# A change to a kernel

A Trainium2 kernel in raw Bass. Each change is traced through the code before it is run; then its result is given, and at the end why.

## The inputs

From the reference program:

~~~python
D_MODEL = 1024
BATCH = 1
SEQ = 512
DEPTH = 2
CHUNK = 64
RMS_EPS = 1e-6
DN_WIDTH = D_MODEL // 2
DN_DHEAD = 128
DN_HEADS = DN_WIDTH // DN_DHEAD
DN_CONV = 4
SA_WIDTH = D_MODEL // 4
SA_DHEAD = 64
SA_HEADS = SA_WIDTH // SA_DHEAD
SA_DKV = SA_DHEAD
IDX_HEADS = 4
IDX_DHEAD = 64
IDX_TOPK_MAX = 256
Q_BLOCK = 128
HG_WIDTH = D_MODEL // 4
HG_DHEAD = 64
HG_HEADS = HG_WIDTH // HG_DHEAD
D_MIX = DN_WIDTH + SA_WIDTH + HG_WIDTH
D_FF = 2816
FFN_CONV = 3
SPLIT_SIZES = (DN_WIDTH, DN_WIDTH, DN_WIDTH, DN_WIDTH, DN_HEADS, DN_HEADS,
               SA_WIDTH, SA_DKV, SA_DKV, IDX_HEADS * IDX_DHEAD, IDX_DHEAD, IDX_HEADS,
               HG_WIDTH, HG_WIDTH, HG_WIDTH, HG_WIDTH)
D_IN = sum(SPLIT_SIZES)
SPLIT_POINTS = tuple(int(p) for p in np.cumsum(SPLIT_SIZES)[:-1])
HEAD_DIM = 64
LRU_WIDTH = D_MODEL // 2
LRU_BLOCKS = LRU_WIDTH // HEAD_DIM
SB_HEADS = D_MODEL // 256
FOX_HEADS = D_MODEL // 256
SB_WIDTH = SB_HEADS * HEAD_DIM
CONV_WIDTH = 4
LRU_C = 8.0
def setup_inputs(seed=0):
    out = dict(first_inputs(seed))
    for name, value in second_inputs(seed + 1).items():
        if name != "x":
            out[name + "_2"] = value
    return out
def setup_inputs(seed=0):
    import zlib
    import numpy as np
    out = dict(_drawn_inputs(seed))
    spreads = {}
    factors = {'hg_lb': 7.337,
     'hg_norm': 2.996,
     'b_fgate_2': 34.216,
     'conv_b_2': 2.889,
     'b_rgate_2': 57.214,
     'b_igate_2': 32.888,
     'g_qk_2': 3.513}
    for name, (base, spread) in spreads.items():
        noise = np.random.default_rng([zlib.crc32(name.encode()), seed]).standard_normal(out[name].shape)
        drawn = base * np.exp(spread * noise) if base else spread * noise
        out[name] = __import__('jax').numpy.asarray(drawn.astype(out[name].dtype))
    for name, factor in factors.items():
        out[name] = (out[name] * factor).astype(out[name].dtype)
    return out
~~~

## The kernel

This version passes the check below. Parts that the changes do not touch are left out, as marked.

~~~python
from contextlib import ExitStack
import math
import numpy as np
import concourse.bass as bass
from concourse import mybir
ALU = mybir.AluOpType
ACT = mybir.ActivationFunctionType
F32 = mybir.dt.float32
FR = mybir.dt.float32r
U32 = mybir.dt.uint32
AX = mybir.AxisListType.X
ENGINES = ("pe", "act", "dve", "pool", "sp")
# ... lines 13 to 40 left out
class Window:
# ... lines 42 to 49 left out
    def add(self, a, b, active):
# ... lines 51 to 57 left out
        self.mode, self.loaded, self.moving, self.ends, self.last, self.floor = None, {}, {}, {}, 0.0, floor
# ... lines 59 to 90 left out
        self.sem, self.by, self.load, self.rests, self.n = None, 0, None, False, None
    def then_inc(self, sem, n):
        if n:
            value = self.queue.program.value
            value[sem] = value.get(sem, 0) + n
            self.sem, self.by = sem, n
            return sem, value[sem]
class Queue:
    def __init__(self, program, lane, eng):
        self.program, self.eng, self.sem, self.waits = program, eng, f"{lane}_{eng}", []
    def wait_ge(self, *pairs):
        self.waits += flat(list(pairs))
    def put(self, issue, cost, tables=None):
        s = Step(self, issue, self.waits, cost, tables)
        s.section = self.program.section
        self.waits = []
        self.program.steps.append(s)
        return s
# ... lines 109 to 112 left out
    def matmul(self, out, lhsT, rhs, **kw):
        records, n, m = 1 if lhsT.dtype == FR else 2, width(rhs), width(lhsT)
        s = self.put(lambda e: e.matmul(out, lhsT, rhs, **kw), records * max(records * n, 2 * m) / 2.4)
        s.tile, s.records, s.size = tile_of(lhsT, out), records, n
        s.out, s.stop = out, kw["stop"]
        return s
# ... lines 119 to 123 left out
    def activation(self, out, x, func, **kw):
        tables = (kw.pop("table"),) if "table" in kw else TABLES.get(func)
        kw = {k: v for k, v in kw.items() if v is not None}
        cost = 60 + 0.88 * width(out) + 90 * ("scale" in kw and not isinstance(kw["scale"], float))
        return self.put(lambda e: e.activation(out, x, func, **kw), cost, tables)
    def tensor_tensor(self, out, a, b, op):
        return self.vector(lambda e: e.tensor_tensor(out, a, b, op), width(out))
    def scalar_tensor_tensor(self, out, a, scalar, b, op0, op1, **kw):
        return self.vector(lambda e: e.scalar_tensor_tensor(out, a, scalar, b, op0, op1, **kw), width(out), 185.0 if kw else 125.0)
    def tensor_scalar(self, out, a, s1, s2, op0, *op1):
        return self.vector(lambda e: e.tensor_scalar(out, a, s1, s2, op0, *op1), width(out), 110.0, 0.8)
# ... lines 135 to 146 left out
    def copy_predicated(self, out, mask, data):
        return self.vector(lambda e: e.copy_predicated(out, mask, data), width(out))
# ... lines 149 to 158 left out
        self.pe, self.act, self.dve, self.pool, self.sp = (Queue(program, name, e) for e in ENGINES)
# ... lines 160 to 175 left out
def graph(steps):
    value, made, last = {}, {}, {}
# ... lines 178 to 182 left out
        last[s.queue] = s
# ... lines 184 to 282 left out
        for sem, value in s.waits:
# ... lines 284 to 287 left out
        for sem, value in need.items():
# ... lines 289 to 295 left out
        self.ap, self.sem, self.free, self.full = ap, sem, [], None
# ... lines 297 to 347 left out
P = 128
S = 512
# ... lines 350 to 357 left out
NEG = -1.0e30
# ... lines 359 to 373 left out
NCONST = _columns(CONST, [("ident", 128), ("ones", 128), ("blk64", 128), ("lt", 128), ("strict", 64), ("tri", 64),
                          ("eye", 64), ("nm1", 64), ("nm1t", 64), ("mb", 160), ("hm", 384), ("half", 2), ("reset", 512)])
CONST2 = {}
NCONST2 = _columns(CONST2, [("past", 128), ("ntri", 128), ("nones", 128), ("later", 128), ("sel", 4)])
def constants():
    i = np.arange(128)
    r, c = i[:, None], i[None, :]
    same = (r // 64) == (c // 64)
    r6, c6 = r % 64, np.arange(64)[None, :]
    a = np.zeros((128, NCONST), np.float32)
    def put(name, m, k=0):
        a[:, CONST[name] + k:CONST[name] + k + m.shape[1]] = m
    put("ident", r == c)
# ... lines 387 to 397 stand in the diff
    for n, b in enumerate((1, 2, 4, 8, 16, 32)):
        put("hm", (r6 // (2 * b) == c6 // (2 * b)) & (c6 // b % 2 == 1) & (r6 // b % 2 == 0), 64 * n)
    put("half", np.concatenate([r < 64, r >= 64], 1))
    put("reset", np.tile(c6 > 0, (128, 8)))
    b2 = np.zeros((128, NCONST2), np.float32)
    def put2(name, m, k=0):
        b2[:, CONST2[name] + k:CONST2[name] + k + m.shape[1]] = m
    put2("past", r < c)
    put2("ntri", -1.0 * (r >= c))
    put2("nones", -np.ones((128, 128)))
    put2("later", NEG * (c > r))
    put2("sel", -1.0 * ((r == np.arange(4)) | (r == 32 + np.arange(4))))
    return a, b2
HALVES = (slice(0, 256), slice(256, 512))
class Memory:
    def __init__(self, nc, ctx, A):
# ... lines 414 to 426 left out
        self.spinner = self.program.spinner = self.ones = self.place("spinner", [P, P], FR)
        self.program.zeros = self.place("zeros", [P, 32], FR)
        self.same64 = self.place("same64", [P, P], FR)
# ... lines 430 to 432 left out
        for i in range(4):
            t = Slot(self.place(f"tmp{i}", [P, S]))
            t.fr = self.place(f"tmp{i}r", [P, S], FR, self.top - 4 * S)
# ... lines 436 to 440 left out
        self.hh = self.place("hh", [P, NT, S], FR)
        self.hl = self.place("hl", [P, NT, S], FR)
# ... lines 443 to 445 left out
        for i, w in enumerate(self.parts.slots):
            w.hi, w.lo = self.place(f"wh{i}", [P, 1024], FR), self.place(f"wl{i}", [P, 1024], FR)
        at = self.top
        self.ah = self.place("ah", [P, NF, S], FR, at)
        self.al = self.place("al", [P, NF, S], FR, at + NF * S * 4)
        self.gv = Turn([Slot(self.place(f"gv{i}", [P, S], F32, at + 2 * NF * S * 4 + 2048 * i)) for i in range(4)] + [self.acc])
        self.mod_sum = Slot(self.place("mod_sum", [P, S], F32, 229344 - 2048))
        self.high = Slot(self.place("high", [P, S], FR, 229344 - 4096))
        layout1(self, at)
        layout2(self, at)
        self.banks = [Slot(ctx.enter_context(nc.psum_tensor(f"bank{i}", [P, S], F32))) for i in range(8)]
# ... lines 457 to 467 left out
    def place(self, name, shape, dtype=F32, at=None):
        n = (4 * int(np.prod(shape[1:])) + 31) // 32 * 32
        if at is None:
            at = self.top
            self.top += n
        assert at + n <= 229344, (name, at, n)
        return self.nc.alloc_sbuf_tensor_at(name, shape, dtype, offset=at)
    def k(self, name, n=128, i=0):
        at = CONST[name] + i
        return self.con[:, at:at + n]
    def k2(self, name, n=128, i=0):
# ... lines 479 to 486 left out
def chunk(mem, src, cols, parts=None):
    q, r, w = mem.weights, mem.raw.next(), parts or mem.parts.next()
    n = width(src)
    q.sp.wait_ge(r.free)
    landed = q.sp.dma_start(r.ap[:, 0:n], src.rearrange("p k m -> p (k m)")).then_inc(r.sem, 16)
    q.act.wait_ge(landed, w.free)
    w.hi_ready = q.act.activation(w.hi[:, 0:n], r.ap[:, 0:n], ACT.Copy).then_inc(q.act.sem, 1)
    q.dve.wait_ge(w.hi_ready)
    w.lo_ready = q.dve.tensor_tensor(w.lo[:, 0:n], r.ap[:, 0:n], w.hi[:, 0:n].bitcast(F32), ALU.subtract).then_inc(q.dve.sem, 1)
    r.free = [w.lo_ready]
    w.h = w.hi[:, 0:n].rearrange("p (k m) -> p k m", m=cols)
    w.l = w.lo[:, 0:n].rearrange("p (k m) -> p k m", m=cols)
# ... lines 499 to 516 left out
def product(mem, dram, cols, xh, xl, x_ready, bank, chunks=(8,), modulate=False):
# ... lines 518 to 522 left out
        w.free = [done]
# ... lines 524 to 531 left out
        w.free = [w.done]
# ... lines 533 to 540 left out
        w.free = [w.done]
# ... lines 542 to 548 left out
        t.free = [half.free for half in t.half]
# ... lines 550 to 556 left out
        t.free = [squared]
# ... lines 558 to 565 left out
        b.done = q.pe.matmul(b.ap[:, j:j + 1], t.ap[:, P * n:P * n + P], mem.k("ones", 1), start=start and n == 0, stop=stop and j == blocks[-1]).then_inc(q.pe.sem, 1)
    t.free = [b.done]
# ... lines 568 to 576 left out
    b.free = [mean]
# ... lines 578 to 590 left out
    stat.free, to.free, to.laid = [laid], [], laid
# ... lines 592 to 599 left out
    b.free = [s.then_inc(q.pe.sem, 1)]
# ... lines 601 to 606 left out
def normed(mem, gain, shift=None, mod_ready=None):
    used = []
    for i in range(NT):
        mem.h_ready[i] = [None, None]
    for h, c in enumerate(HALVES):
# ... lines 612 to 618 left out
        def parts(i):
            t = ts[i]
            q.act.wait_ge(t.full)
            if shift is None:
                hi = q.act.activation(mem.hh[:, i, c], t.ap[:, :], ACT.Copy).then_inc(q.act.sem, 1)
                q.dve.wait_ge(hi)
                lo = q.dve.tensor_tensor(mem.hl[:, i, c], t.ap[:, :], mem.hh[:, i, c].bitcast(F32), ALU.subtract).then_inc(q.dve.sem, 1)
            else:
                hi = q.act.activation(mem.hh[:, i, c], t.ap[:, :], ACT.Identity, bias=shift(i)).then_inc(q.act.sem, 1)
                q.dve.wait_ge(hi)
                lo = q.dve.scalar_tensor_tensor(mem.hl[:, i, c], t.ap[:, :], shift(i), mem.hh[:, i, c].bitcast(F32), ALU.add, ALU.subtract).then_inc(q.dve.sem, 1)
# ... lines 630 to 634 left out
def post_norm(mem, m, m_ready, gain):
    old = [list(r) for r in mem.x_ready]
    for h, c in enumerate(HALVES):
# ... lines 638 to 643 left out
        def add(i):
# ... lines 645 to 650 left out
        mem.r[h] = half_rstd(mem, h, mem.banks[5])
def start(mem):
    q, A, eps = mem.norm, mem.A, mem.eps
    mem.eps_set = []
# ... lines 655 to 658 left out
    mem.spinner_set = q.act.activation(mem.spinner[:, :], mem.acc.ap[:, 0:P], ACT.Copy).then_inc(q.act.sem, 1)
    mem.acc.free = [mem.spinner_set]
    mem.spinner_set = [mem.spinner_set, q.pool.memset(mem.program.zeros[:, :].bitcast(F32), 0.0).then_inc(q.pool.sem, 1)]
    preload_ln(mem)
    w = mem.weights
    mem.x_ready = [[None, None] for _ in range(NT)]
# ... lines 665 to 673 left out
    mem.small_in = w.sp.dma_start(mem.small[:, :], A["small"]).then_inc("small_in", 16)
    split(mem)
    for h, c in enumerate(HALVES):
        q, acc, tmp, b, blocks = mem.halves[h], mem.acc.half[h], Turn([t.half[h] for t in mem.tmps]), mem.banks[7], (2 * h, 2 * h + 1)
# ... lines 678 to 681 left out
        mem.r[h] = half_rstd(mem, h, b)
# ... lines 683 to 685 left out
    mem.con1_in = mem.weights.sp.dma_start(mem.con[:, 384:], mem.A["con"][:, 384:]).then_inc("con1_in", 16)
    q.act.wait_ge(mem.small_in, mem.h_ready[NT - 1])
    mem.c_ready = q.act.activation(mem.cact[:, :], mem.small[:, 2 * (W1 + W2):2 * (W1 + W2) + 8], ACT.Silu).then_inc(q.act.sem, 1)
# ... lines 689 to 712 left out
    mem.bounds = [[t[:, 16:18], t[:, 18:20], t[:, 20:22]], [t[:, 2:4], t[:, 4:6], t[:, 6:8]]]
    mem.bounds_ready = [rest, minus, least, first]
def up_geglu(mem, l):
    q, bank = mem.ffn, Turn(mem.banks[:5])
    first = together(mem, [mem.A["up1"][l, n] for n in range(3)], mem.banks[0:3])
    for f in range(NF):
# ... lines 719 to 740 left out
        hi = q.act.activation(mem.ah[:, f, :], g.ap[:, :], ACT.Copy).then_inc(q.act.sem, 1)
        q.dve.wait_ge(hi)
        lo = q.dve.tensor_tensor(mem.al[:, f, :], g.ap[:, :], mem.ah[:, f, :].bitcast(F32), ALU.subtract).then_inc(q.dve.sem, 1)
        g.free, v.free = [lo], [s]
        mem.a_ready[f] = [hi, lo]
def up_swiglu(mem, l, j):
    q, bank = mem.ffn, Turn(mem.banks[:5])
    first = together(mem, [mem.A["up2"][l, j, n] for n in range(3)], mem.banks[0:3])
    for f in range(NF):
# ... lines 750 to 754 left out
        g.free = [s]
        q.dve.wait_ge(s, done[1])
        s = q.dve.tensor_tensor(t.ap[:, :], u.ap[:, :], t.ap[:, :], ALU.mult).then_inc(q.dve.sem, 1)
        u.free = [s]
        q.act.wait_ge(s)
        hi = q.act.activation(mem.ah[:, f, :], t.ap[:, :], ACT.Copy).then_inc(q.act.sem, 1)
        q.dve.wait_ge(hi)
        lo = q.dve.tensor_tensor(mem.al[:, f, :], t.ap[:, :], mem.ah[:, f, :].bitcast(F32), ALU.subtract).then_inc(q.dve.sem, 1)
        t.free = [lo]
        mem.a_ready[f] = [hi, lo]
def down(mem, dram, xh, xl, x_ready, chunks, take, halved=1, spare=None, norm=True):
# ... lines 766 to 774 left out
    for h, c in enumerate(HALVES):
        blocks, sums = (2 * h, 2 * h + 1), mem.banks[7]
# ... lines 777 to 799 left out
        b.free = [s]
        m_ready[i] = [s, s] if h is None else [s, None] if h == 0 else [m_ready[i][0], s]
    return take
def add_x(mem, gain, mod_ready, last=False):
# ... lines 804 to 808 left out
        b.free = [s]
# ... lines 810 to 830 left out
        b.free = [done[-1]]
    mem.crow_ready, mem.crow_used = done, []
def modulation_steps(mem):
    q = mem.modulate
    for l in range(DEPTH):
# ... lines 836 to 848 left out
        for j in range(3):
            gain, sc, gt = (mem.dmod[:, l, 2 * j, :], mem.mod[:, l, 24 * j + 8:24 * j + 16],
# ... lines 851 to 894 left out
        w.free = [done]
def transposes(mem, q, b, blocks, wait):
    for n, x in enumerate(blocks):
        q.pe.wait_ge(wait, b.free)
        s = q.pe.transpose(b.ap[0:width(x), P * n:P * n + x.shape[0]], x, mem.k("ident")).then_inc(q.pe.sem, 1 if n == len(blocks) - 1 else 0)
    return s
def sum_squares(mem, q, y, y_ready, ones, b, t):
# ... lines 902 to 905 left out
    hi = q.act.activation(high.ap[:, :], y, ACT.Square).then_inc(q.act.sem, 1)
    q.pool.wait_ge(squared, hi)
    lo = q.pool.tensor_tensor(t.fr[:, :], t.ap[:, :], high.ap[:, :].bitcast(F32), ALU.subtract).then_inc(q.pool.sem, 1)
    q.pe.wait_ge(hi, b.free, mem.spinner_set, mem.same64_set)
    m = q.pe.matmul(b.ap[:, :], ones[:, :], high.ap[:, :], start=True, stop=False).then_inc(q.pe.sem, 1)
    high.free = [m, lo]
    q.pe.wait_ge(lo)
    return q.pe.matmul(b.ap[:, :], ones[:, :], t.fr[:, :], start=False, stop=True).then_inc(q.pe.sem, 1)
def head_rstd(mem, q, y, y_ready, ones, n, b, t):
    summed = sum_squares(mem, q, y, y_ready, ones, b, t)
    q.act.wait_ge(summed)
    log = q.act.activation(t.ap[:, :], b.ap[:, :], ACT.Ln, bias=mem.eps[:, 0:1], scale=1.0 / n, table="natural_log").then_inc(q.act.sem, 1)
    b.free, t.free = [log], []
    q.act.wait_ge(log)
    return q.act.activation(t.ap[:, :], t.ap[:, :], ACT.Exp, scale=-0.5).then_inc(q.act.sem, 1)
def to_mix(mem, q, i, y, y_ready, gain, r, r_ready, t, times=None, times_ready=None):
# ... lines 922 to 928 left out
    hi = q.act.activation(mem.hh[:, i, :], t.ap[:, :], ACT.Copy).then_inc(q.act.sem, 1)
    q.dve.wait_ge(hi)
    lo = q.dve.tensor_tensor(mem.hl[:, i, :], t.ap[:, :], mem.hh[:, i, :].bitcast(F32), ALU.subtract).then_inc(q.dve.sem, 1)
    t.free = [lo]
    mem.mix_ready[i] = [hi, lo]
def run(mem):
    A = mem.A
    mem.modulation = modulation_steps(mem)
    mem.out_done = []
    start(mem)
    for l in range(DEPTH):
        mem.program.section = "first", l
        mixer1(mem, l)
        mem.program.section = None
# ... lines 943 to 967 left out
def finish(mem):
    q = mem.output
    q.sp.wait_ge(mem.out_done)
    q.sp.end()
def layout1(mem, at):
    def put(name, shape, dtype=F32):
        nonlocal at
        t = mem.place(name, shape, dtype, at)
        at += (4 * int(np.prod(shape[1:])) + 31) // 32 * 32
        return t
    first = at
    mem.pairs = []
    for p in range(2):
# ... lines 981 to 989 left out
        v.qk = put(f"dqk{p}", [P, 8, 64])
        v.s = Turn([Slot(put(f"ds{p}{i}", [P, 2, P])) for i in range(2)])
        v.u = Turn([Slot(put(f"du{p}{i}", [P, 2, P])) for i in range(2)])
        if p == 0:
            mem.sz = mem.place("sz", [P, 4, S], F32, k_at)
        mem.pairs.append(v)
# ... lines 996 to 1002 stand in the diff
        w.hi, w.lo = (mem.place(f"w{n}1{i}", [P, 1024], FR, b_at + 8192 * i + 4096 * (n == "l")) for n in "hl")
    mem.av = mem.place("av", [P, 5, 64], F32, at)
    at += 1024
    mem.gs = put("gs", [P, 308])
    mem.qi, mem.ki = put("qi", [P, 4, S]), put("ki", [P, S])
    mem.ysa = mem.qi.rearrange("p (t x) s -> p t x s", x=2)[:, :, 0, :]
    mem.score = [put("b0", [P, P])] + [put(f"score{i}", [P, P * (i + 1)]) for i in range(1, 4)]
    mem.logit = [Slot(put(f"logit{i}", [P, S])) for i in range(2)]
    mem.apt = Slot(put("apt", [P, S]))
    mem.ast = [Slot(put(f"ast{i}", [P, 8])) for i in range(6)]
    mem.hq, mem.hk, mem.hb, mem.hg = (mem.place(n, [P, 2, S], F32, 16512 + 4096 * i) for i, n in enumerate(("hq", "hk", "hb", "hg")))
    mem.hi = put("hi", [P, 4, 256])
    mem.he, mem.ht = mem.acc, Turn([mem.mod_sum, Slot(put("ht", [P, S]))])
    mem.ha, mem.hkd = Slot(put("ha", [P, 8, 64])), Slot(put("hkd", [P, 4, P]))
    mem.hs = Slot(put("hs", [P, 64, 7]))
    mem.hgl = put("hgl", [P, 2, 8])
    assert at <= 229344 - 4096, at
    mem.m_mix = mem.place("m_mix", [P, NT, S], F32, first)
def mixer1(mem, l):
    A, B, tmps = mem.A, mem.banks, mem.tmps
    before = list(mem.x_ready)
    mem.high.free, mem.mod_sum.free = list(mem.crow_used), list(mem.crow_used)
    x_free = normed(mem, lambda i: mem.p1(l, "mix_pre", i))
    parked = [None] * NT
    if l:
        for i in range(NT):
            q = mem.output
            q.sp.wait_ge(mem.x_ready[i])
            parked[i] = q.sp.dma_start(A["out"][:, i, :], mem.x[:, i, :]).then_inc(f"park{i}", 16)
    x_free += parked
    mem.padded = []
    q = mem.lane("padding")
    q.pool.wait_ge(before)
    mem.padded.append(q.pool.memset(mem.qi[:, :, :], 0.0).then_inc(q.pool.sem, 1))
    for v in mem.pairs:
        for u in v.u.slots:
            q.pool.wait_ge(before)
# ... lines 1040 to 1052 left out
        projections.append(done)
        return b, done
    def spread(x, n):
        return x.unsqueeze(2).to_broadcast([x.shape[0], x.shape[1], n])
    def rep(m, n):
        return m.unsqueeze(1).to_broadcast([m.shape[0], n, m.shape[1]])
# ... lines 1059 to 1065 stand in the diff
    def gates():
        q, t = mem.lane("gates"), tmps[0]
        b, done = project(21)
        q.dve.wait_ge(done)
        k1 = q.dve.tensor_copy(mem.ki[0:64, :], b.ap[0:64, :]).then_inc(q.dve.sem, 1)
        q.dve.wait_ge(done)
        k2 = q.dve.tensor_copy(mem.ki[64:128, :], b.ap[0:64, :]).then_inc(q.dve.sem, 1)
        q.dve.wait_ge(done, t.free)
        rows = q.dve.tensor_copy(t.ap[:, :], b.ap[:, :]).then_inc(q.dve.sem, 1)
        b.free = [k1, k2, rows]
        b = B[2]
        turned = transposes(mem, q, b, [t.ap[:, P * j:P * j + P] for j in range(4)], rows)
        t.free = [turned]
        bj = b.ap[:, :].rearrange("p (j x) -> p j x", j=4)[:, :, 64:128]
        dt = rep(mem.p1(l, "dt", 0, 4), 4)
        q.dve.wait_ge(turned)
        wi = q.dve.tensor_scalar(g4["wi"], bj[:, :, 0:4], 0.0625, None, ALU.mult).then_inc(q.dve.sem, 1)
        q.dve.wait_ge(turned, mem.small_in)
        x = q.dve.tensor_tensor(g4["x"], bj[:, :, 8:12], dt, ALU.add).then_inc(q.dve.sem, 1)
        q.act.wait_ge(wi, x)
        s = q.act.activation(g4["beta"], bj[:, :, 4:8], ACT.Exp, scale=-1.0).then_inc(q.act.sem, 1)
        b.free = [wi, x, s]
        q.dve.wait_ge(s)
# ... lines 1089 to 1094 stand in the diff
        s = q.act.activation(G["e"], G["e"], ACT.Exp, scale=-1.0).then_inc(q.act.sem, 1)
        s = log1p(mem, q, G["sp"], G["e"], G["w"], G["z"], [s])
        q.dve.wait_ge(s)
        s = q.dve.scalar_tensor_tensor(G["sp"], G["x"], 0.0, G["sp"], ALU.max, ALU.add).then_inc(q.dve.sem, 1)
        q.act.wait_ge(mem.small_in, before)
# ... lines 1100 to 1109 stand in the diff
            halves.append(q.dve.tensor_scalar(gh[:, 16 * i:16 * i + 16], G["g"], mem.k("half", 1, i), None, ALU.mult).then_inc(q.dve.sem, 1))
        b = B[3]
        q.pe.wait_ge(g, b.free)
        q.pe.matmul(b.ap[:, 0:16], mem.k("lt"), G["g"], start=True, stop=True).then_inc(q.pe.sem, 1)
        q.pe.matmul(b.ap[:, 16:32], mem.k("blk64"), G["g"], start=True, stop=True).then_inc(q.pe.sem, 1)
        q.pe.wait_ge(halves)
        m = q.pe.matmul(b.ap[:, 32:64], mem.k("ones"), gh, start=True, stop=True).then_inc(q.pe.sem, 1)
        q.dve.wait_ge(m)
        sums = q.dve.tensor_copy(mem.gs[:, 128:160], b.ap[:, 0:32]).then_inc(q.dve.sem, 1)
        q.act.wait_ge(m, sums)
        last = q.act.activation(gl, b.ap[:, 32:64], ACT.Exp).then_inc(q.act.sem, 1)
        b.free = [last]
        q.act.wait_ge(sums)
        eg = q.act.activation(G["eG"], G["G"], ACT.Exp).then_inc(q.act.sem, 1)
        q.dve.wait_ge(eg, beta)
        bexp = q.dve.tensor_tensor(G["bexp"], G["eG"], G["beta"], ALU.mult).then_inc(q.dve.sem, 1)
        q.dve.wait_ge(sums)
# ... lines 1127 to 1133 stand in the diff
            for e in range(2):
                u = 4 * kind + 2 * p + e
                b, done = project(u)
                w = lambda k: mem.p1(l, "conv", 12 * k + u)
                y = dst[:, e, :]
                q.act.wait_ge(done)
                s = q.act.activation(y, b.ap[:, :], ACT.Copy, scale=w(3)).then_inc(q.act.sem, 1)
                for k in (2, 1, 0):
                    z = 3 - k
                    q.dve.wait_ge(s)
                    s = q.dve.scalar_tensor_tensor(dst[:, e, z:], b.ap[:, 0:S - z], w(k), dst[:, e, z:], ALU.mult, ALU.add).then_inc(q.dve.sem, 1)
# ... lines 1145 to 1147 left out
                if kind < 2:
                    t, b = in_tmp.next(), prep.next()
                    m = sum_squares(mem, q, y, s, mem.ones, b, t)
# ... lines 1151 to 1154 left out
                    inverse = q.act.activation(t.ap[:, :], t.ap[:, :], ACT.Exp, scale=-0.5, bias=mem.eps[:, 1:2] if kind == 0 else None).then_inc(q.act.sem, 1)
# ... lines 1156 to 1160 left out
    def dn_prepare(p, d, gt):
        q, v = mem.lane(f"dn_prepare{p}"), mem.pairs[p]
        bA, bB, bC, bM, bMT, bV, bK = mem.bA, mem.bB, mem.bC, mem.bM, mem.bMT, mem.bV, mem.bK
        q_ready, k_ready, v_ready = ([d[n, 0], d[n, 1]] for n in range(3))
        r = dict(p=p)
        def chunks(b, lhs, rhs, wait):
            for j in range(4):
                for e in range(2):
                    for h in range(2):
                        at = P * j + 64 * h
# ... lines 1171 to 1189 stand in the diff
            for x in range(2):
# ... lines 1191 to 1212 stand in the diff
        M = q.dve.tensor_tensor(bM.ap[:, :, :], cols(b), bA.ap[:, :, :], ALU.mult).then_inc(q.dve.sem, 1)
        b.free = [M]
        b = prep.next()
        qk = chunks(b, v.k, v.q, [q_ready, k_ready])
        q.dve.wait_ge(qk, decay_b)
        r["qk"] = q.dve.tensor_tensor(v.qk[:, :, :], cols(b), bB.ap[:, :, :], ALU.mult).then_inc(q.dve.sem, 1)
        b.free = [r["qk"]]
        r["q"] = []
        for e, (t, factor) in enumerate(factors):
            q.dve.wait_ge(factor, qk)
# ... lines 1223 to 1226 left out
        for x in range(8):
            for h in range(2):
                r0 = slice(64 * h, 64 * h + 64)
                q.pe.wait_ge(M, b.free)
                m = q.pe.matmul(b.ap[r0, 64 * x:64 * x + 64], bM.ap[r0, x, :], mem.k("ident")[r0, 64 * h:64 * h + 64], start=True, stop=True).then_inc(q.pe.sem, 1)
# ... lines 1232 to 1247 stand in the diff
                    r0 = slice(64 * h, 64 * h + 64)
                    to = b.ap[r0, 32 * x:32 * x + 32]
                    to = to.rearrange("p (c s) -> p c s", s=rhs.shape[-1]) if len(rhs.shape) > 3 else to
                    q.pe.wait_ge(wait, b.free)
                    m = q.pe.matmul(to, lhs[r0, x], rhs[r0, x], start=True, stop=True).then_inc(q.pe.sem, 1)
# ... lines 1253 to 1259 stand in the diff
            some = lambda b: b.ap[:, 0:256].rearrange("p (x c s) -> p x c s", x=8, s=w)
            mx = squares(b, bMT.ap, blocks(X, w, 0), [MT, xs])
            q.dve.wait_ge(mx, cleared)
            ys = q.dve.tensor_tensor(blocks(Y, w, 0), some(b), rep(mem.k("mb", 32, 32 * n), 8).rearrange("p x (c s) -> p x c s", s=w), ALU.mult).then_inc(q.dve.sem, 1)
            b.free = [ys]
            b2 = prep.next()
            yz = squares(b2, Y.ap, blocks(Z, w, 1), [ys, zs])
            if n < 4:
# ... lines 1268 to 1279 stand in the diff
        blank = q.pool.memset(mem.bZ[:, :, :], 0.0).then_inc(q.pool.sem, 1)
        for h in range(2):
            r0 = slice(64 * h, 64 * h + 64)
            q.act.wait_ge(zs, blank)
            apart.append(q.act.activation(mem.bZ[r0, :, 64 * h:64 * h + 64], Z.ap[r0, :, :], ACT.Copy).then_inc(q.act.sem, 1))
        r["kdec"], bv, bk, v_turned, k_turned = [], [], [], [], []
        for e in range(2):
# ... lines 1287 to 1291 left out
            q.dve.wait_ge(m, gt["beta"], bV.free)
            s = q.dve.tensor_tensor(bV.ap[:, e, :, :], b3, spread(G["beta"][:, h::4], P), ALU.mult).then_inc(q.dve.sem, 1)
# ... lines 1294 to 1299 left out
            q.dve.wait_ge(m, gt["bexp"], bK.free)
            s = q.dve.tensor_tensor(bK.ap[:, e, :, :], b3, spread(G["bexp"][:, h::4], P), ALU.mult).then_inc(q.dve.sem, 1)
            q.dve.wait_ge(m, gt["kdf"])
            s2 = q.dve.tensor_tensor(v.kdec[:, e, :, :], b3, spread(G["kdf"][:, h::4], P), ALU.mult).then_inc(q.dve.sem, 1)
# ... lines 1304 to 1307 left out
        for e in range(2):
# ... lines 1309 to 1313 left out
            s = q.act.activation(v.u0[:, e, :, :], b.ap[:, :].rearrange("p (j x) -> p j x", j=4), ACT.Copy).then_inc(q.act.sem, 1)
# ... lines 1315 to 1320 left out
            q.act.wait_ge(m2, k_turned, kk, qk)
            s = q.act.activation(v.wk[:, e, :], b.ap[:, :], ACT.Copy).then_inc(q.act.sem, 1)
            b.free = [s]
            r["wk"].append(s)
        Z.free = apart
        bM.free = bMT.free = [m, m2]
        bV.free, bK.free = [m], [m2]
        return r
    def dn_scan(r, gt):
# ... lines 1330 to 1333 left out
        for n in range(8):
            h, j = n % 2, n // 2
            r0, at, u = slice(64 * h, 64 * h + 64), 64 * n, v.u.next()
            if n:
# ... lines 1338 to 1342 left out
                u_ready = q.dve.tensor_tensor(u.ap[r0, :, :], v.u0[r0, :, j, :], b.ap[r0, 0:256].rearrange("p (e x) -> p e x", e=2), ALU.subtract).then_inc(q.dve.sem, 1)
# ... lines 1344 to 1348 left out
            if n < 7:
# ... lines 1350 to 1353 left out
                if n:
                    new_ready = []
                    for e in range(2):
                        g = 16 * h + 4 * j + 2 * p + e
                        q.dve.wait_ge(m, state_ready, new.free, gt["gl"])
                        new_ready.append(q.dve.scalar_tensor_tensor(new.ap[:, e, :], state.ap[:, e, :], gl[:, g:g + 1], b.ap[:, P * e:P * e + P], ALU.mult, ALU.add).then_inc(q.dve.sem, 1))
# ... lines 1360 to 1364 left out
            for e in range(2):
# ... lines 1366 to 1369 left out
                q.pe.wait_ge(u_ready, r["qk"], b.free)
                mo = q.pe.matmul(o, u.ap[:, e, :], v.qk[:, 2 * j + e, :], start=n == 0, stop=True).then_inc(q.pe.sem, 1)
            q.act.wait_ge(mo, r["q"])
            s = q.act.activation(v.q[:, :, at:at + 64], b.ap[:, 0:P].rearrange("p (e x) -> p e x", e=2), ACT.Copy).then_inc(q.act.sem, 1)
# ... lines 1374 to 1388 left out
    def dn_out(rs, zd):
        q = mem.lane("dn_out")
        for r in rs:
            v = mem.pairs[r["p"]]
            for e in range(2):
                h, rt, t = 2 * r["p"] + e, prep_tmp[0], prep_tmp[1]
                r_ready = head_rstd(mem, q, v.q[:, e, :], r["o"], mem.ones, P, prep.next(), rt)
                to_mix(mem, q, h, v.q[:, e, :], r["o"], mem.p1(l, "dn_norm"), rt, r_ready, t, mem.sz[:, h, :], zd[h])
    def heads(q, i, b, done, free, scale=None):
# ... lines 1398 to 1447 left out
    def dsa_project(free):
# ... lines 1449 to 1455 left out
        k1 = q.dve.tensor_copy(mem.ki[0:64, :], b.ap[0:64, :]).then_inc(q.dve.sem, 1)
        q.dve.wait_ge(done)
        k2 = q.dve.tensor_copy(mem.ki[64:128, :], b.ap[0:64, :]).then_inc(q.dve.sem, 1)
        q.dve.wait_ge(done, t.free)
        rows = q.dve.tensor_copy(t.ap[:, :], b.ap[:, :]).then_inc(q.dve.sem, 1)
        b.free = [k1, k2, rows]
        b = B[6]
        m = transposes(mem, q, b, [t.ap[:, P * j:P * j + P] for j in range(4)], rows)
        t.free = [m]
# ... lines 1465 to 1468 left out
        b.free = v_ready
        return q_ready, [k1, k2], v_ready
    def dsa_attend(chosen, ready):
# ... lines 1472 to 1492 left out
        def values(i, h, L, ready):
            n, q = P * (i + 1), mem.lane(f"dsa{h % 2}")
            ti, lo, b = h // 2, 64 * (h % 2), dsa.next()
# ... lines 1496 to 1510 left out
        before = None
        for i in range(4):
            for h in range(4):
                L = logits(i, h)
                if before:
                    values(*before)
                before = (i, h, *L)
# ... lines 1518 to 1543 left out
            d["gl", i] = q.pool.memset(mem.hgl[:, i, 0:1], 0.0).then_inc(q.pool.sem, 1)
# ... lines 1545 to 1572 left out
        t.free = [m]
        q.act.wait_ge(m, KD.free)
        kd = q.act.activation(KD.ap[:, :, :], b.ap[:, :].rearrange("p (j x) -> p j x", j=4), ACT.Copy).then_inc(q.act.sem, 1)
        b.free = [kd]
# ... lines 1577 to 1586 left out
        KD.free = [m]
# ... lines 1588 to 1592 left out
        t.free, b.free = [states], [states]
# ... lines 1594 to 1607 left out
        a = q.dve.tensor_tensor(AT.ap[:, :, :], cols(b), rep(mem.k("eye", 64), 8), ALU.mult).then_inc(q.dve.sem, 1)
        b.free = [a]
# ... lines 1610 to 1659 left out
        t.free, AT.free, SN.free = [m], [m], [m]
        q.act.wait_ge(m, s, e2)
        y = q.act.activation(mem.hb[:, ti, :], b.ap[:, :], ACT.Copy).then_inc(q.act.sem, 1)
        b.free = [y]
# ... lines 1664 to 1670 left out
    gt = gates()
# ... lines 1672 to 1682 left out
    mem.projected = list(projections)
    mem.mix_ready = [None] * NT
    dn_out([r0, r1], zd)
    q = mem.lane("dsa_out")
    for i in range(2):
        q.act.wait_ge(attended, mem.projected)
        hi = q.act.activation(mem.hh[:, 4 + i, :], mem.ysa[:, i, :], ACT.Copy).then_inc(q.act.sem, 1)
        q.dve.wait_ge(hi)
        lo = q.dve.tensor_tensor(mem.hl[:, 4 + i, :], mem.ysa[:, i, :], mem.hh[:, 4 + i, :].bitcast(F32), ALU.subtract).then_inc(q.dve.sem, 1)
# ... lines 1692 to 1698 left out
        mem.x_ready[i] = [q.sp.dma_start(mem.x[:, i, :], A["out" if l else "x"][:, i, :]).then_inc(f"x_back{i}", 16)] * 2
    m_ready = [[None, None] for _ in range(NT)]
    for w in mem.spare1:
        w.free = [b.free for b in (mem.bA, mem.bB, mem.bC, mem.bM, mem.bMT, mem.bV, mem.bK)]
# ... lines 1703 to 1705 left out
def layout2(mem, at):
    def put(name, shape, dtype=F32):
        nonlocal at
        t = mem.place(name, shape, dtype, at)
        at += (4 * int(np.prod(shape[1:])) + 31) // 32 * 32
        return t
    low, end = mem.free2
# ... lines 1713 to 1718 left out
    mem.ntri, mem.nones, mem.sel = small("ntri", [P, P], FR), small("nones", [P, P], FR), small("sel", [P, 4], FR)
    mem.lsm, mem.ftm, mem.g8 = small("lsm", [P, 40]), small("ftm", [P, 16]), small("g8", [P, 2])
    mem.wr, mem.wi = put("wr", [P, 4, P]), put("wi", [P, 4, P])
    mem.lru = Turn([Slot() for i in range(2)])
    mem.spare2 = [Slot(), Slot()]
    for i, (L, w) in enumerate(zip(mem.lru.slots, mem.spare2)):
        w.hi, w.lo = (mem.place(f"w{n}2{i}", [P, 1024], FR, at + 4096 * (n == "l")) for n in "hl")
        L.u, L.r, L.i, L.a, L.g = (put(f"l{n}{i}", [P, S]) for n in "uriag")
    mem.ylru = put("ylru", [P, 4, S])
    mem.sq, mem.sk = put("sbq", [P, 2, S]), put("sbk", [P, 4, S])
    mem.sv, mem.fv = put("sbv", [P, 4, 256]), put("fxv", [P, 4, 256])
    mem.ssl = mem.place("ssl", [P, 1280], FR, at)
    mem.ssp, mem.sw = Slot(put("ssp", [P, 1280])), Slot(put("sw", [P, 1280]))
# ... lines 1732 to 1740 left out
def mixer2(mem, l, gate, mod_ready):
    A, B, tmps = mem.A, mem.banks, mem.tmps
    before = list(mem.x_ready)
# ... lines 1744 to 1815 left out
    def fox_project():
        q, d, b2, tmp = mem.lane("fox_in"), {}, B[7], Turn(tmps[2:4])
# ... lines 1818 to 1833 left out
    def fox_gates():
# ... lines 1835 to 1862 left out
        hi = q.act.activation(both[0:4, :], e, ACT.Copy).then_inc(q.act.sem, 1)
        q.dve.wait_ge(hi)
        lo = q.dve.tensor_tensor(both[32:36, :], e, both[0:4, :].bitcast(F32), ALU.subtract).then_inc(q.dve.sem, 1)
# ... lines 1866 to 1873 left out
    def fox_attention(ready, v_ready, columns, rows):
# ... lines 1875 to 1898 left out
        def values(ti, hp, i, L, l_ready):
            h, lo, q, n, pt = 2 * ti + hp, 64 * hp, mem.lane(f"fox{i % 2}"), P * (i + 1), mem.fpt.next()
# ... lines 1901 to 1915 left out
        before, sums, multiplied = None, [], []
        for ti in range(2):
            for hp in range(2):
                for i in range(4):
                    L = logits(ti, hp, i)
                    if before:
                        values(*before)
                    before = (ti, hp, i, *L)
        values(*before)
        return [done[0:2], done[2:4]]
    def sb_attention(ready, v_ready, columns, rows):
        done, banks, bo, tmp, start = [], Turn(B[2:4]), B[4], Turn(tmps[0:2]), [0, 512, 896, 1152]
        sp, w = mem.ssp, mem.sw
        for ti in range(2):
            for hp in range(2):
                h, lo = 2 * ti + hp, 64 * hp
# ... lines 1932 to 2105 left out
    def put(base, table, name, m):
        k = base + table[name]
        small[:, k:k + m.shape[1]] = m
# ... lines 2109 to 2155 left out
~~~

## The check

Each version is built for the chip and then run in the instruction-level simulator with its race detector on. The run must end, and the outputs must be finite and agree with the reference within bounds. A version can fail by a data race, a semaphore race, a deadlock, NaN or inf, wrong values, a read of memory that it has not written, or a refusal by the build. The simulator fills memory that was never written with NaN and refuses most reads of bytes that still belong to an earlier tile.

## Change 1, to the kernel above

~~~diff
--- before.py
+++ after.py
@@ -387,11 +387,11 @@
     put("ones", np.ones((128, 128)))
     put("blk64", same)
     put("lt", same & (r <= c))
-    put("strict", c6 < r6)
-    put("tri", c6 >= r6)
+    put("strict", NEG * (c6 >= r6))
+    put("tri", NEG * (c6 < r6))
     put("eye", c6 == r6)
-    put("nm1", -1.0 * ((r6 % 2 == 1) & (c6 == r6 - 1)))
-    put("nm1t", -1.0 * ((c6 % 2 == 1) & (r6 == c6 - 1)))
+    put("nm1", 1.0 * ((r6 % 2 == 1) & (c6 == r6 - 1)))
+    put("nm1t", 1.0 * ((c6 % 2 == 1) & (r6 == c6 - 1)))
     for n, b in enumerate((2, 4, 8, 16, 32)):
         even = np.array([c for c in range(64) if c // b % 2 == 0])[None, :]
         put("mb", (r6 // (2 * b) == even // (2 * b)) & (r6 // b % 2 == 1), 32 * n)
@@ -996,7 +996,6 @@
     b_at = at
     mem.bA, mem.bB, mem.bC, mem.bM, mem.bMT = (Slot(put(n, [P, 8, 64])) for n in ("bA", "bB", "bC", "bM", "bMT"))
     mem.bZ = mem.place("bZ", [P, 8, P], F32, b_at + 2048 * 3)
-    mem.bM.fr, mem.bMT.fr = (mem.place(f"b{i}r", [P, S], FR, b_at + 2048 * i) for i in (3, 4))
     mem.bV, mem.bK = Slot(put("bV", [P, 2, 4, P])), Slot(put("bK", [P, 2, 4, P]))
     mem.spare1 = [Slot(), Slot()]
     for i, w in enumerate(mem.spare1):
@@ -1059,7 +1058,7 @@
     def cols(b):
         return b.ap[:, :].rearrange("p (x s) -> p x s", s=64)
     G = {}
-    for n, name in enumerate(("x", "e", "w", "z", "wi", "beta", "sp", "g", "G", "GL", "eG", "bexp", "kdf", "ghi", "glo")):
+    for n, name in enumerate(("x", "e", "w", "z", "wi", "beta", "sp", "g", "G", "GL", "eG", "bexp", "kdf", "nbeta")):
         G[name] = mem.gs[:, 16 * n:16 * n + 16]
     gh, gl, ea = mem.gs[:, 240:272], mem.gs[:, 272:304], mem.gs[:, 304:308]
     g4 = {n: v.rearrange("p (j h) -> p j h", j=4) for n, v in G.items()}
@@ -1089,6 +1088,8 @@
         s = q.dve.tensor_scalar(G["beta"], G["beta"], 1.0, None, ALU.add).then_inc(q.dve.sem, 1)
         q.dve.wait_ge(s)
         beta = q.dve.reciprocal(G["beta"], G["beta"]).then_inc(q.dve.sem, 1)
+        q.dve.wait_ge(beta)
+        nbeta = q.dve.tensor_scalar(G["nbeta"], G["beta"], -1.0, None, ALU.mult).then_inc(q.dve.sem, 1)
         q.act.wait_ge(x)
         s = q.act.activation(G["e"], G["x"], ACT.Abs).then_inc(q.act.sem, 1)
         q.act.wait_ge(s)
@@ -1100,10 +1101,6 @@
         a = q.act.activation(ea, mem.p1(l, "a_log", 0, 4), ACT.Exp).then_inc(q.act.sem, 1)
         q.dve.wait_ge(s, a)
         g = q.dve.scalar_tensor_tensor(g4["g"], g4["sp"], -1.0, rep(ea, 4), ALU.mult, ALU.mult).then_inc(q.dve.sem, 1)
-        q.act.wait_ge(g)
-        hi = q.act.activation(G["ghi"].bitcast(FR), G["g"], ACT.Copy).then_inc(q.act.sem, 1)
-        q.dve.wait_ge(hi)
-        lo = q.dve.tensor_tensor(G["glo"].bitcast(FR), G["g"], G["ghi"], ALU.subtract).then_inc(q.dve.sem, 1)
         halves = []
         for i in range(2):
             q.dve.wait_ge(g)
@@ -1127,7 +1124,7 @@
         s = q.dve.tensor_tensor(G["kdf"], G["GL"], G["G"], ALU.subtract).then_inc(q.dve.sem, 1)
         q.act.wait_ge(s)
         kdf = q.act.activation(G["kdf"], G["kdf"], ACT.Exp).then_inc(q.act.sem, 1)
-        return dict(wi=wi, beta=beta, g=[hi, lo], G=sums, bexp=bexp, kdf=kdf, gl=last, ki=[k1, k2])
+        return dict(wi=wi, beta=beta, nbeta=nbeta, g=g, G=sums, bexp=bexp, kdf=kdf, gl=last, ki=[k1, k2])
     def dn_project(p):
         q, v, d = mem.lane("dn_in"), mem.pairs[p], {}
         for kind, dst in enumerate((v.q, v.k, v.v)):
@@ -1171,19 +1168,15 @@
                         q.pe.wait_ge(wait, b.free)
                         m = q.pe.matmul(b.ap[64 * h:64 * h + 64, 64 * (2 * j + e):64 * (2 * j + e) + 64], lhs[:, e, at:at + 64], rhs[:, e, at:at + 64], start=True, stop=True).then_inc(q.pe.sem, 1)
             return m
-        factors, differences, strict, sums = [], [], [], []
-        for e, low in enumerate((bM, bMT)):
+        factors, differences, sums = [], [], []
+        for e in range(2):
             h, t, b = 2 * p + e, prep_tmp[e], prep.next()
-            for ap, free, g in ((t.fr[:, :], t.free, "ghi"), (low.fr[:, :], low.free, "glo")):
-                q.pool.wait_ge(gt["g"], free)
-                s = q.pool.tensor_tensor(ap.rearrange("p (j s) -> p j s", j=4), spread(G[g][:, h::4], P), rep(mem.k("lt"), 4), ALU.mult).then_inc(q.pool.sem, 1)
-                q.pe.wait_ge(s, b.free)
-                m = q.pe.matmul(b.ap[:, :], mem.ones[:, :], ap, start=g == "ghi", stop=g == "glo").then_inc(q.pe.sem, 1)
-            low.free = [m]
+            for j in range(4):
+                q.pe.wait_ge(gt["g"], b.free)
+                m = q.pe.matmul(b.ap[:, P * j:P * j + P], G["g"][:, 4 * j + h:4 * j + h + 1].to_broadcast([P, P]), mem.k("lt"), start=True, stop=True).then_inc(q.pe.sem, 1)
             sums.append((t, b, m))
-        for e in range(2):
-            q.pool.wait_ge(gt["beta"], bC.free)
-            strict.append(q.pool.tensor_tensor(bC.ap[:, e::2, :], spread(G["beta"][:, 2 * p + e::4], 64), rep(mem.k("strict", 64), 4), ALU.mult).then_inc(q.pool.sem, 1))
+        q.act.wait_ge(mem.con1_in, bC.free)
+        x_eye = q.act.activation(bC.ap[:, :, :], rep(mem.k("eye", 64), 8), ACT.Copy).then_inc(q.act.sem, 1)
         for e, (t, b, m) in enumerate(sums):
             h = 2 * p + e
             b4 = b.ap[:, :].rearrange("p (j b s) -> p j b s", j=4, b=2)
@@ -1191,22 +1184,20 @@
                 r0 = slice(64 * x, 64 * x + 64)
                 q.dve.wait_ge(m, gt["G"], bB.free)
                 differences.append(q.dve.tensor_tensor(bB.ap[r0, e::2, :], spread(G["G"][r0, h::4], 64), b4[r0, :, x, :], ALU.subtract).then_inc(q.dve.sem, 1))
-            q.act.wait_ge(m, differences)
+            q.act.wait_ge(m, differences, t.free)
             s = q.act.activation(t.ap[:, :], b.ap[:, :], ACT.Exp).then_inc(q.act.sem, 1)
             b.free = [s]
             factors.append((t, s))
         q.dve.wait_ge(differences, bA.free)
-        below = q.dve.tensor_scalar(bA.ap[:, :, :], bB.ap[:, :, :], 0.0, None, ALU.min).then_inc(q.dve.sem, 1)
+        below = q.dve.tensor_tensor(bA.ap[:, :, :], bB.ap[:, :, :], rep(mem.k("strict", 64), 8), ALU.add).then_inc(q.dve.sem, 1)
         q.act.wait_ge(below)
         s = q.act.activation(bA.ap[:, :, :], bA.ap[:, :, :], ACT.Exp).then_inc(q.act.sem, 1)
-        q.pool.wait_ge(s, strict)
-        decay_a = q.pool.tensor_tensor(bA.ap[:, :, :], bA.ap[:, :, :], bC.ap[:, :, :], ALU.mult).then_inc(q.pool.sem, 1)
+        q.pool.wait_ge(s, gt["nbeta"])
+        decay_a = q.pool.tensor_tensor(bA.ap[:, :, :].rearrange("p (j e) s -> p j e s", e=2), bA.ap[:, :, :].rearrange("p (j e) s -> p j e s", e=2), g4["nbeta"][:, :, 2 * p:2 * p + 2].unsqueeze(3).to_broadcast([P, 4, 2, 64]), ALU.mult).then_inc(q.pool.sem, 1)
         q.dve.wait_ge(below)
-        s = q.dve.tensor_scalar(bB.ap[:, :, :], bB.ap[:, :, :], -1.0, 0.0, ALU.mult, ALU.min).then_inc(q.dve.sem, 1)
+        s = q.dve.scalar_tensor_tensor(bB.ap[:, :, :], bB.ap[:, :, :], -1.0, rep(mem.k("tri", 64), 8), ALU.mult, ALU.add).then_inc(q.dve.sem, 1)
         q.act.wait_ge(s)
-        s = q.act.activation(bB.ap[:, :, :], bB.ap[:, :, :], ACT.Exp).then_inc(q.act.sem, 1)
-        q.pool.wait_ge(s)
-        decay_b = q.pool.tensor_tensor(bB.ap[:, :, :], bB.ap[:, :, :], rep(mem.k("tri", 64), 8), ALU.mult).then_inc(q.pool.sem, 1)
+        decay_b = q.act.activation(bB.ap[:, :, :], bB.ap[:, :, :], ACT.Exp).then_inc(q.act.sem, 1)
         b = prep.next()
         kk = chunks(b, v.k, v.k, k_ready)
         q.dve.wait_ge(kk, decay_a, bM.free)
@@ -1232,16 +1223,14 @@
         q.act.wait_ge(m, bMT.free)
         MT = q.act.activation(bMT.ap[:, :, :], cols(b), ACT.Copy).then_inc(q.act.sem, 1)
         b.free = [MT]
-        X, Z, Y = bA, bB, bC
-        q.dve.wait_ge(M)
-        s = q.dve.tensor_tensor(X.ap[:, :, :], bM.ap[:, :, :], rep(mem.k("nm1", 64), 8), ALU.mult).then_inc(q.dve.sem, 1)
-        q.dve.wait_ge(s)
-        xs = q.dve.tensor_tensor(X.ap[:, :, :], X.ap[:, :, :], rep(mem.k("eye", 64), 8), ALU.add).then_inc(q.dve.sem, 1)
-        bM.free = [s, MT]
-        q.pool.wait_ge(MT, r["qk"])
-        s = q.pool.tensor_tensor(Z.ap[:, :, :], bMT.ap[:, :, :], rep(mem.k("nm1t", 64), 8), ALU.mult).then_inc(q.pool.sem, 1)
-        q.pool.wait_ge(s)
-        zs = q.pool.tensor_tensor(Z.ap[:, :, :], Z.ap[:, :, :], rep(mem.k("eye", 64), 8), ALU.add).then_inc(q.pool.sem, 1)
+        X, Z, Y = bC, bB, bA
+        q.act.wait_ge(r["qk"])
+        z_eye = q.act.activation(Z.ap[:, :, :], rep(mem.k("eye", 64), 8), ACT.Copy).then_inc(q.act.sem, 1)
+        q.dve.wait_ge(M, x_eye)
+        xs = q.dve.copy_predicated(X.ap[:, :, :], rep(mem.k("nm1", 64), 8).bitcast(U32), bM.ap[:, :, :]).then_inc(q.dve.sem, 1)
+        bM.free = [xs, MT]
+        q.dve.wait_ge(MT, z_eye)
+        zs = q.dve.copy_predicated(Z.ap[:, :, :], rep(mem.k("nm1t", 64), 8).bitcast(U32), bMT.ap[:, :, :]).then_inc(q.dve.sem, 1)
         def squares(b, lhs, rhs, wait):
             for x in range(8):
                 for h in range(2):
@@ -1253,7 +1242,7 @@
             return m
         def blocks(x, w, u):
             return x.ap[:, :, :].rearrange("p x (c u s) -> p x c u s", u=2, s=w)[:, :, :, u, :]
-        q.pool.wait_ge(decay_a)
+        q.pool.wait_ge(M)
         cleared = q.pool.memset(blocks(Y, 2, 1), 0.0).then_inc(q.pool.sem, 1)
         for n in range(5):
             w, b = 2 << n, prep.next()
@@ -1268,12 +1257,12 @@
                 b = prep.next()
                 xy = squares(b, Z.ap, blocks(Y, w, 0), [ys, zs])
                 q.dve.wait_ge(xy, xs, mx)
-                xs = q.dve.tensor_tensor(blocks(X, w, 0), blocks(X, w, 0), some(b), ALU.subtract).then_inc(q.dve.sem, 1)
+                xs = q.dve.tensor_tensor(blocks(X, w, 0), blocks(X, w, 0), some(b), ALU.add).then_inc(q.dve.sem, 1)
                 b.free = [xs]
                 q.pool.wait_ge(yz, xy)
                 cleared = q.pool.memset(blocks(Y, 2 * w, 1), 0.0).then_inc(q.pool.sem, 1)
             q.dve.wait_ge(yz, zs, xy)
-            zs = q.dve.tensor_tensor(blocks(Z, w, 1), blocks(Z, w, 1), some(b2), ALU.subtract).then_inc(q.dve.sem, 1)
+            zs = q.dve.tensor_tensor(blocks(Z, w, 1), blocks(Z, w, 1), some(b2), ALU.add).then_inc(q.dve.sem, 1)
             b2.free = [zs]
         X.free, Y.free, apart = [mx], [yz], []
         q.pool.wait_ge(mx, bM.free)
~~~

### Trace

1. The hunks in order.
   - Constants: `strict` and `tri` become additive masks of 0 or NEG. `nm1` and `nm1t` become +1 masks.
   - Layout: the `bM.fr` and `bMT.fr` aliases go.
   - `G` names: slots 13 and 14 (`ghi`, `glo`) become `nbeta` in slot 13.
   - `gates`: one DVE `nbeta` is added, the hi/lo split goes, and the returned `g` is now the DVE value.
   - `dn_prepare`, sums: two FR matmuls on Pool-made operands become four fp32 matmuls per `e`. The Pool `strict` product in bC becomes an ACT copy of `eye`.
   - `dn_prepare`, decay: additive masks, `nbeta` on Pool, and `decay_b` straight from ACT.
   - Inverse: X, Z, Y move from bA, bB, bC to bC, bB, bA. `copy_predicated` is used, `cleared` waits for M, and subtract becomes add.

2. Masks. `NEG * (c6 >= r6)` is 0 (or -0.0) for c6 < r6 and -1e30 elsewhere. bA is exp(G_r - G_c + strict). For r=5, c=2 the exponent is a sum of non-positive gates. For r=2, c=5 it is about -1e30, giving 0. bB is exp(-(G_r - G_c) + tri), kept for c6 >= r6, where G_c - G_r is not positive. At r=c it is exp(0)=1. Could a positive exponent survive without the old `min`? Only masked entries are positive, and -1e30 swamps them. No inf follows.

3. Sign. M was beta·decay·kk, and the factor is now `nbeta` = -beta. The old X was eye plus (-1)·M on the first subdiagonal. The new X is eye with the negated M copied in, the same number. In a trip, `mx` is M·X negated, so `ys` and the product Z^T·Y flip, and adding replaces subtracting. `yz` = Y^T·Z flips too, and Z adds. At n=0 (w=2), a middle trip n=2 (w=8) and n=4 (w=32, Z only), both updates change together. The algebra closes.

4. Predicate mask. Is a float mask legal as U32? 1.0 is nonzero bits. `1.0 * False` is +0.0, all zero bits. Shapes are [P,8,64] for all three operands, all in SBUF from partition 0, so the quadrant hazard does not arise.

5. `nbeta` broadcast. The view of bA is [P,4,2,64]. The second operand is `g4["nbeta"][:, :, 2p:2p+2]` with its last dim spread to 64. Index x=2j+e matches column 4j+2p+e. That is three free dims, as `ys` already uses. Both inputs are SBUF, which suits Pool. The Pool step waits `gt["nbeta"]`, incremented by DVE after the reciprocal.

6. Gate slots. `nbeta` takes columns 208:224. `gh` starts at 240, so nothing overlaps. `G` and `GL` stay at 128:160, where `sums` writes them.

7. Sums by matmul. lhsT is `G["g"][:, 4j+h]` broadcast to 128 columns and rhs is `lt`, so every output row holds the running sum within each 64-token block. Four matmuls fill columns 0:128 to 384:512 of one bank, each start=True. Does a later start harm the earlier ones? The Trainium skill's page "PSUM — Partial Sum Buffer" says only bits are cleared and the data stays; nothing accumulates afterwards. DVE waits the last `m`, and by the TensorE page matmuls complete in program order. fp32 gives no rounding concern against the split pair.

8. Constants on arrival. `lt`, `strict`, `tri`, `eye` and `nm1` lie at columns 384 and up, loaded under `con1_in`. The new PE read of `lt` waits `gt["g"]`, the value that the `gates` matmul on `lt` waits for. DVE reads of `strict` follow `gt["G"]`, which follows the DVE reads of `half`. ACT reads `eye` after an explicit `mem.con1_in`.

9. bA as Y. `decay_a` is read by M on DVE. `cleared` waits M, then `memset`. `ys` waits `mx`, which depends on MT and so on M. The last `cleared` precedes the n=4 `ys`, then `yz`, and `Y.free=[yz]` guards the next p. Closed.

10. bB as Z. `z_eye` waits `r["qk"]`, the last read of `decay_b`. `zs` waits MT and `z_eye`. `Z.free = apart` guards p=1. Closed.

11. bM and bMT under bZ. `bM.free=[xs, MT]` covers the DVE and PE reads of bM. The DVE `zs` read of bMT comes before the n=0 `yz` and `xy`, which wait `zs`. The next `xs` waits `xy`, and the final `mx` follows. The blank memset waits that `mx`. Closed.

12. bC as X. Within a layer `x_eye` waits `bC.free`. For p=1 this is the n=4 `mx` of p=0, after every write of X. What of layer 1? The old Pool writes waited `gt["beta"]`, a value of the same layer. The new one waits only `con1_in` and the stale `[mx]`. bC's bytes are also spare1's weights, since `b_at + 8192 * i` covers 16384 bytes and bC is at 4096:6144. Layout 1 also starts at `at`, the same base as `ah` and layout 2, and `al` is placed from `at + NF * S * 4`. The `ea` write in `gates` does wait `before`; `x_eye` does not.

13. Can `x_eye` run early in layer 1? That depends on where it lands on ACT. If it stays behind the layer-1 `normed` or `gates` ACT steps, or behind the `half_rstd` ending the previous phase, ACT has already waited on PE work issued after the `down` matmuls, and the bytes are idle. If it can be placed right after layer 0's `dn_prepare0` work, it races with spare1 weights. The deciding lines, `graph` and the ordering code 178 to 282 together with the use of `section`, are left out. The hazard is possible, not shown.

14. Temporaries. `t.free` moved from the Pool write to the ACT Exp, which is now the first writer of `t.ap`. The FR view of `t` is still used by `sum_squares` under its own waits. `decay_b` is now an ACT value, and the qk product waits for it.

15. Weighing. Arithmetic, shapes, operands and in-layer orders all close. The riskiest access is the ACT `eye` copy into bC. `q.act.wait_ge(mem.con1_in, bC.free)` closes it inside a layer, but across layers it rests on the ACT order alone. A data race in layer 1 is the only fault in view, and it needs a placement that the printed lines do not establish. The forecast is a pass with a marked reservation for that race.

Verdict before the run: it passes the check (chance of passing: 62 in 100).

### Result

The version read memory that it had not written, or went out of bounds.

~~~text
RuntimeError: Attempt to read data for sbuf tensor bC_117 (id: 74) accessed memory that's potentially conflicting with
  - al_85 (line 474, 
~~~

## Trying a fix

Steps 12 and 13 found this. The cut message names `bC_117` read over bytes of `al_85`; 474 is the allocation line in `place`. The layer-1 `x_eye` likely preceded layer 0's `al` writes. It needs a same-layer wait; `gt["beta"]` is the one the old bC write had.

~~~diff
--- before.py
+++ after.py
@@ -1176,5 +1176,5 @@
                 m = q.pe.matmul(b.ap[:, P * j:P * j + P], G["g"][:, 4 * j + h:4 * j + h + 1].to_broadcast([P, P]), mem.k("lt"), start=True, stop=True).then_inc(q.pe.sem, 1)
             sums.append((t, b, m))
-        q.act.wait_ge(mem.con1_in, bC.free)
+        q.act.wait_ge(mem.con1_in, gt["beta"], bC.free)
         x_eye = q.act.activation(bC.ap[:, :, :], rep(mem.k("eye", 64), 8), ACT.Copy).then_inc(q.act.sem, 1)
         for e, (t, b, m) in enumerate(sums):
~~~

`gt["beta"]` follows the layer's projection, which follows `normed` and the previous feed-forward's reads of `al`, so the `eye` copy can no longer precede those uses. The other new first writers wait for `gt` values or for work behind them. The wait adds no cycle, because `beta` needs nothing from `dn_prepare`, and it takes no space. What remains is a wrong value or race that this error hid, which the in-layer orders make unlikely. Chance of passing: 88 in 100.

The patched version passed the check.

The run confirms that waiting for `gt["beta"]` before `x_eye` removes the reported fault; the patched version was not run on a chip. It does not show where the ACT copy landed in the failing version, which the try guessed with "likely". The try's chain from the last read of `al` through `normed` and the projection to `gt["beta"]` rests partly on left-out lines, among them most of the body of `project`. The patch cures the fault and keeps every part of the change. It gives up the overlap of the `eye` copy with the same layer's work up to `beta`.

## Why change 1 failed

A first write into shared bytes must be ordered after the last use of those bytes in the phase before. The rule comes from the layout: layout 1 is placed from `at` and `mem.al` from `at + NF * S * 4`, and the message shows that bC lies over bytes of `al`. Before the change, the Pool product into bC read `G["beta"]`, so its data wait gave that order as well.

The code gave both uses the same bytes with no wait that puts the layer-1 `x_eye` after the last use of `al`. The Trainium skill's architecture page calls unsynced concurrent access to the same memory a real hazard. A chip with this order would lose the identity in X (not run).

The trace in hindsight. Step 12 had the missing wait and the shared base. Step 13 then made the verdict depend on where the copy lands on ACT, and step 15 let the cross-layer case rest "on the ACT order alone" and forecast a pass.

What had to be checked was the wait list. At a layer's first `dn_prepare`, `q.act.wait_ge(mem.con1_in, bC.free)` contains no value of the current layer, and the input is a constant. The removed wait for `gt["beta"]` descends from `project(21)` and so from the layer's own input; the patched version has it again. The passing code also shows that position was not relied on: `q.act.wait_ge(mem.small_in, before)` guards `ea`, and the `qi` memset waits `before`.

Step 13 took the spare1 weights as the partner, while the message names `al`. Step 15 called the fault a data race; the check reported a read of bC whose bytes conflict with another tensor.

To carry over. When a buffer's first write changes from a product of computed data to a copy of a constant, the old data wait goes with it. If other phases use the same bytes, check that the new wait list still holds a value that comes after their last use of them. A value computed from the current layer's input can serve, and so can one like `before`, taken from the end of the previous phase.
